# A change to a kernel

A Trainium2 kernel in raw Bass. Each change is traced through the code before it is run; then its result is given, and at the end why.

## The inputs

From the reference program:

~~~python
D_MODEL = 1024
BATCH = 1
SEQ = 512
DEPTH = 1
DEC_BATCH = 1
DEC_SEQ = 64
PAST_LEN = 512
CHUNK = 64
SSM_WIDTH = D_MODEL
SSM_GROUP = 16
SSM_GROUPS = SSM_WIDTH // SSM_GROUP
SSM_STATE = 64
N_HEADS = 16
HEAD_DIM = 64
N_KV_HEADS = 4
Q_PER_KV = N_HEADS // N_KV_HEADS
ATT_WIDTH = N_HEADS * HEAD_DIM
KV_WIDTH = N_KV_HEADS * HEAD_DIM
WINDOW = 128
WIN_CHUNKS = WINDOW // CHUNK
N_MEM = 256
X_HEADS = 4
X_HEAD_DIM = D_MODEL // X_HEADS
X_WIDTH = X_HEADS * X_HEAD_DIM
D_FF = 4 * D_MODEL
EPS = 1e-6
NEG_INF = -1e30
OFF_Q = SSM_WIDTH
OFF_K = OFF_Q + ATT_WIDTH
OFF_V = OFF_K + KV_WIDTH
OFF_GS = OFF_V + KV_WIDTH
OFF_GA = OFF_GS + D_MODEL
IN_WIDTH = OFF_GA + D_MODEL
kernel_name = "hybrid_s5_swa_streaming_step"
~~~

The reference program's inputs, by name, type and shape:

~~~text
x_prompt: float32 [1, 512, 1024]
x_sample: float32 [1, 64, 1024]
mem_prompt: float32 [1, 256, 1024]
cache_win_k: float32 [1, 1, 128, 4, 64]
cache_win_v: float32 [1, 1, 128, 4, 64]
state_ssm_re: float32 [1, 1, 64, 64]
state_ssm_im: float32 [1, 1, 64, 64]
cache_mem_k: float32 [1, 1, 256, 4, 256]
cache_mem_v: float32 [1, 1, 256, 4, 256]
norm_mix_pre: float32 [1, 1024]
norm_mix_post: float32 [1, 1024]
w_in: float32 [1, 1024, 4608]
ssm_a_re: float32 [1, 64, 64]
ssm_a_im: float32 [1, 64, 64]
ssm_log_dt: float32 [1, 64]
ssm_b_re: float32 [1, 64, 64, 16]
ssm_b_im: float32 [1, 64, 64, 16]
ssm_c_re: float32 [1, 64, 16, 64]
ssm_c_im: float32 [1, 64, 16, 64]
ssm_d: float32 [1, 1024]
w_glu: float32 [1, 1024, 1024]
attn_sinks: float32 [1, 16]
p_ssm: float32 [1, 1024, 1024]
p_att: float32 [1, 1024, 1024]
w_out: float32 [1, 1024, 1024]
norm_x_pre: float32 [1, 1024]
norm_x_post: float32 [1, 1024]
norm_mem: float32 [1, 1024]
w_xq: float32 [1, 1024, 1024]
w_xk: float32 [1, 1024, 1024]
w_xv: float32 [1, 1024, 1024]
w_xo: float32 [1, 1024, 1024]
norm_ff_pre: float32 [1, 1024]
norm_ff_post: float32 [1, 1024]
w_ff1: float32 [1, 1024, 4096]
w_ff2: float32 [1, 4096, 1024]
~~~

## The kernel

This version passes the check below. Parts that the changes do not touch are left out, as marked.

~~~python
import math
from contextlib import ExitStack
import concourse.bass as bass
from concourse import mybir
F32 = mybir.dt.float32
F32R = mybir.dt.float32r
I32 = mybir.dt.int32
ACT = mybir.ActivationFunctionType
ALU = mybir.AluOpType
AX = mybir.AxisListType
P = 128
D = 1024
# ... lines 13 to 22 left out
SB = 4
NB = TT // SB
NBP = TP // SB
# ... lines 26 to 55 left out
def build(nc, a):
    ds = bass.ds
    ctx = ExitStack()
    with ctx:
# ... lines 60 to 106 left out
        sq = at(N0, "sq", [P, 2, TT])
        raw = at(N0 + 2 * TT * 4, "raw", [P, 2, TT])
# ... lines 109 to 129 left out
        xd = nxt("xd", [P, 2, 2, 2, SB, 16])
        xm = nxt("xm", [P, 2, PB, 32])
        zm = [nxt("zm0", [P, 2, PB, SB + 1, 16])]
# ... lines 133 to 140 left out
        prod = nxt("prod", [P, 2, PB, SB + 1, 16])
# ... lines 142 to 148 left out
        zm.append(nxt("zm1", [P, 2, PB, SB + 1, 16]))
        zm.append(nxt("zm2", [P, 2, PB, SB + 1, 16]))
# ... lines 151 to 156 left out
        fb = at(N0 + 4 * TT * 4, "fb", [P, 2, SB, PAIRS])
        npwi = at(N0 + 4 * TT * 4 + 1024, "npwi", [P, 5, PAIRS])
        thl = at(N0 + 4 * TT * 4 + 1664, "thl", [P, 3, PAIRS])
        earg = raw
# ... lines 161 to 263 left out
        def by_time(ap):
            return ap.rearrange("p (s c) -> p c s", s=SB)
# ... lines 266 to 291 left out
        in_l = sem("in_l")
        raw_ready = sem("raw_ready")
# ... lines 294 to 398 left out
        out22_done = sem("out22_done")
# ... lines 400 to 481 left out
        def z_block(k, m):
            return z[:, 4 * k:4 * k + 4, :].rearrange("p k (s c) -> p k c s", s=SB)[:, :, NB // 2 * m:NB // 2 * m + NB // 2, :]
        def timed(tile):
            return tile[:].rearrange("p k (c s) -> p k c s", s=SB)
# ... lines 486 to 508 left out
        def last_at(q, p):
            return out22_done, 3 + 4 * (q - 1) + p + 1
# ... lines 511 to 533 left out
        IN_X0, IN_ATT, IN_Y, IN_Y2, IN_MIX, IN_FF = (8 * n for n in range(6))
# ... lines 535 to 540 left out
        def _(sp):
# ... lines 542 to 582 left out
            def inputs_by_time(m):
                for b in range(2):
                    for q in range(SB):
# ... lines 586 to 588 left out
            def outputs_by_channel(m):
                sp.wait_ge(y_stored, 16 * (m + 1))
                for b in range(2):
                    for jj in range(2):
                        for g in range(2):
                            r = 64 * b + 32 * jj + 16 * g
                            sp.dma_start(z[r:r + 16, m, :].rearrange("k (s c) -> k s c", s=SB),
# ... lines 596 to 613 left out
            for t0, name in ((T_PATT, "p_att"), (T_GLU, "w_glu"), (T_PSSM, "p_ssm"), (T_WOUT, "w_out"), (T_XK, "w_xk"),
                             (T_XV, "w_xv"), (T_XQ, "w_xq"), (T_XO, "w_xo")):
                for j in range(8):
# ... lines 617 to 671 left out
                    if t0 == T_WOUT and j == 4:
                        sp.wait_ge(in_l, IN_MIX + KT)
# ... lines 674 to 735 left out
        def _(pool):
# ... lines 737 to 768 left out
            def in_table(m):
                if m:
                    pool.wait_ge(tab_ps, 2 * m - 1)
                sh = [P, PB, SB, 16]
                for c, (f0, f1, op) in enumerate(((0, 1, ALU.subtract), (1, 0, ALU.add))):
                    for i, (f, b) in enumerate(((f0, 0), (f1, 1))):
                        fa = fb[:, f, :, ds(PB * m, PB)].rearrange("p s j -> p j s").unsqueeze(3).broadcast_to(sh)
                        ba = btab[:, b, :, ds(PB * m, PB)].rearrange("p k j -> p j k").unsqueeze(2).broadcast_to(sh)
                        last = g.tensor_tensor(prod[:, i, :, 0:SB, :], fa, ba, ALU.mult)
                    seq(last)
                    halves = [prod[:, i, :, 0:SB, :].rearrange("p (b j) s k -> p b j (s k)", b=2) for i in range(2)]
                    g.tensor_tensor(xd[:, c].rearrange("p j b s k -> p b j (s k)"), halves[0], halves[1], op).then_inc(x_tab, 1)
                    pool.wait_ge(x_tab, 2 * m + c + 1)
            def out_table(m):
                if m >= 3:
                    pool.wait_ge(y_ps, m - 2)
                zb = zm[m % 3]
                sh = [P, PB, SB + 1, 16]
                sets = (((pw[:, 0], 0), (pw[:, 1], 1), ALU.subtract), ((npwi[:], 0), (pw[:, 0], 1), ALU.subtract))
                for c, (f0, f1, op) in enumerate(sets):
                    for i, (f, b) in enumerate((f0, f1)):
                        fa = f[:, :, ds(PB * m, PB)].rearrange("p s j -> p j s").unsqueeze(3).broadcast_to(sh)
                        ca = ctab[:, b, ds(PB * m, PB), :].unsqueeze(2).broadcast_to(sh)
                        last = g.tensor_tensor(prod[:, i], fa, ca, ALU.mult)
                    seq(last)
                    last = g.tensor_tensor(zb[:, c], prod[:, 0], prod[:, 1], op)
                    if c == 0:
                        seq(last)
                last.then_inc(tab_ready, 1)
                pool.wait_ge(tab_ready, m + 1)
            def e_table(m):
                if m >= 2:
                    pool.wait_ge(h_ready, m - 1)
                pool.wait_ge(trig_ready, m + 1)
                e0 = earg[:, 0].rearrange("p (j c) -> p j c", j=PB)
                e1 = earg[:, 1].rearrange("p (j c) -> p j c", j=PB)
                g.tensor_tensor(ei[m % 2][:], e0, e1, ALU.mult).then_inc(e_ready, 1)
                pool.wait_ge(e_ready, m + 1)
            pool.wait_ge(disc_v, TURNS_READY)
            pool.wait_ge(st_cp, 3)
            pool.wait_ge(in_h, KT)
            phase_args(0)
            pool.wait_ge(disc_v, FACTORS_READY)
            for m in range(PAIRS // PB):
                in_table(m)
                if m >= 2:
                    phase_args(m)
                out_table(m)
                e_table(m)
                if m == 0:
                    phase_args(1)
            pool.wait_ge(evac_act, 20)
            pool.wait_ge(h_ready, 7)
            for half in range(2):
                there = slice(64 - 64 * half, 128 - 64 * half)
                g.tensor_copy(kx[64 * half:64 * half + 64], z[there, 16:18, :]).then_inc(kx_ready, 1)
                pool.wait_ge(kx_ready, half + 1)
            pool.wait_ge(gemm_done, T_PATT)
            for par in range(2):
                last = g.memset(sc[1][:, par::2, 64 * par:64 * par + 64], -1e30)
            last.then_inc(sc_cleared, 1)
            pool.wait_ge(va_cp, 2)
            for half in range(2):
                there = slice(64 - 64 * half, 128 - 64 * half)
                g.tensor_copy(ksx[64 * half:64 * half + 64], ks[there]).then_inc(kx_ready, 1)
                pool.wait_ge(kx_ready, half + 3)
            for n in range(9):
                pool.wait_ge(rden_ready, n + 1)
                if n:
                    pool.wait_ge(inv_ps, n)
                g.tensor_copy(rdenx[:], rden[:, n % 2, :].unsqueeze(2).broadcast_to([P, 8, HD])).then_inc(rdenx_ready, 1)
            pool.wait_ge(in_h, IN_Y + 1)
            pool.wait_ge(gemm_done, T_PATT + 1)
            for name, first, second, op in (("S1", z_block(0, 1), z_block(1, 1), ALU.subtract),
                                            ("S2", timed(zsum["S1"]), z_block(0, 0), ALU.subtract),
                                            ("S4", z_block(1, 0), timed(zsum["S2"]), ALU.add),
                                            ("S3", z_block(0, 0), z_block(0, 1), ALU.subtract)):
                if name in ("S2", "S4"):
                    pool.wait_ge(sum_ready, 1 if name == "S2" else 2)
                g.tensor_tensor(timed(zsum[name]), first, second, op).then_inc(sum_ready, 1)
            def glu_combine(n):
                ra, rb = glu_raw(n)
                def free(name):
                    if n:
                        pool.wait_ge(wl_done, glu_operand_at(n - 1, name))
                for e in range(2):
                    t = T_GLU + 2 + 2 * n + e
                    pool.wait_ge(w_loaded[raw_slot(t)], 16 * raw_uses(t))
                free("T3")
                g.tensor_tensor(glu_source(n, "T3"), rb[:, 4:8, :], rb[:, 0:4, :], ALU.add).then_inc(comb_ready, 1)
                free("T2")
                pool.wait_ge(comb_ready, glu_comb_at(n, "T3"))
                g.tensor_tensor(glu_source(n, "T2"), glu_source(n, "T3"), ra[:, 0:4, :], ALU.add).then_inc(comb_ready, 1)
                g.tensor_tensor(rb[:, 0:4, :], rb[:, 0:4, :], ra[:, 0:4, :], ALU.add).then_inc(comb_ready, 1)
# ... lines 863 to 870 stand in the diff
                ra, rb = pair_raw(p)
                t = T_FF + 16 * q + 2 * p
                def free(name):
                    if p:
                        pool.wait_ge(wl_done, operand_at(q, p - 1, name))
                    elif q > 1:
                        pool.wait_ge(wl_done, operand_at(q - 1, 3, name))
                def block(name):
                    return operand_source(p, name)
                for e in range(2):
                    pool.wait_ge(w_loaded[raw_slot(t + e)], 16 * raw_uses(t + e))
                free("T3")
                g.tensor_tensor(block("T3"), rb[:, 4:8, :], rb[:, 0:4, :], ALU.add).then_inc(comb_ready, 1)
                free("T2")
                pool.wait_ge(comb_ready, comb_at(q, p, "T3"))
                g.tensor_tensor(block("T2"), block("T3"), ra[:, 0:4, :], ALU.add).then_inc(comb_ready, 1)
                free("T1")
                g.tensor_tensor(block("T1"), rb[:, 0:4, :], ra[:, 0:4, :], ALU.add).then_inc(comb_ready, 1)
                free("T4")
                pool.wait_ge(comb_ready, comb_at(q, p, "T2"))
                g.tensor_tensor(block("T4"), block("T2"), ra[:, 4:8, :], ALU.add).then_inc(comb_ready, 1)
            for q in range(1, QUARTERS):
                for p in range(4):
                    combine(q, p)
            def gain(u, c):
                if c == 0:
                    pool.wait_ge(ssq_ready, u + 1)
                else:
                    pool.wait_ge(ff2_evac, 37 + u)
                g.tensor_tensor(o_tile(u, c), o_tile(u, 0) if c == 0 else s_tile(u), gff[:, 512 * c:512 * c + 512], ALU.mult) \
                 .then_inc(gained, 1)
            pool.wait_ge(gff_loaded, 16)
            for c in range(2):
                for u in range(4 - c):
                    gain(u, c)
                    if c and u == 0:
                        pool.wait_ge(th_ready, 1)
                        y = oh[0:TS].rearrange("p c x -> p (c x)")
                        g.tensor_tensor(y, y, x_row("h"), ALU.add).then_inc(yh_ready, 1)
        @block.scalar
        def _(act):
            seq = Chain(act, act_seq)
            s_ = nc.scalar
            def split_h(t, j):
                if isinstance(t, int):
                    w = raw_slot(t)
                    act.wait_ge(w_loaded[w], 16 * raw_uses(t))
                else:
                    w = j % 2
                    act.wait_ge(w_loaded[w], 8 * (t - w) + 16)
                if not isinstance(t, int):
                    act.wait_ge(gemm_done, t - 3)
                elif t >= T_FF + 16 and 8 <= (t - T_FF) % 16 < 11:
                    act.wait_ge(gemm_done, product_at((t - T_FF) // 16, 3, ("RA1", "T2", "T3")[(t - T_FF) % 16 - 8]))
                elif T_PSSM <= t < T_PSSM + 3:
                    act.wait_ge(gemm_done, glu_product_at(2, ("RA1", "T2", "T3")[t - T_PSSM]))
                elif t >= 4 and t != T_FF + 2:
                    act.wait_ge(gemm_done, g_count(t - 3))
                s_.activation(halves_of(t, j)[0][:], wraw[w][:], ACT.Copy).then_inc(wh_done, 1)
            def result(j):
                return gp[:, 2 * (j % 2):2 * (j % 2) + 2, 0:HT]
            def halves(ap):
                return ap.rearrange("p (h c) -> p h c", h=2)
            act.dma_start(gmix[:], a["norm_mix_pre"][0].partition_broadcast(P)).then_inc(gmix_loaded, 16)
            for i, name in enumerate(VEC_ROWS[0:4]):
                act.dma_start(vecs[8 * i:8 * i + 8, :], a[name][0].rearrange("(k c) -> k c", c=P)).then_inc(vecs_loaded, 16)
            act.wait_ge(ones_ready, 1)
            s_.activation(rms[:, 0, 0:1], eps[:], ACT.Sqrt)
            def row_root(i):
                n = tok[i][1]
                act.wait_ge(x_loaded[i], 16)
                seq(s_.activation(xsq[i][0:n, :], xin[0:n, i, :], ACT.Square, accum_out=xss[0:n, 0, i:i + 1]))
                s_.activation(xss[0:n, 1, i:i + 1], xss[0:n, 0, i:i + 1], ACT.Sqrt, bias=eps[0:n, 0:1], scale=1.0 / D) \
                  .then_inc(xr_ready, 1)
            def row_h(i):
                t0, n = tok[i]
                act.wait_ge(xnt_ps, i + 1)
                last = s_.activation(aH[:, :, t0:t0 + n].rearrange("p (b k) q -> p b k q", b=2),
                                     row_ps[i].rearrange("p b (k q) -> p b k q", k=4)[:, :, :, 0:n], ACT.Copy)
                last.then_inc(xh_done, 1) if i < 4 else last.then_inc(in_h, KT)
# ... lines 951 to 963 left out
            def cut_h(dst, src):
                n_raw[0] += 1
                act.wait_ge(raw_ready, n_raw[0])
                s_.activation(dst, src, ACT.Copy).then_inc(in_h, 1)
            def evac_z(t, j):
# ... lines 969 to 974 left out
                elif t < 2:
                    u = z[:, t, :].rearrange("p (s c) -> p c s", s=SB)
                    s_.activation(u[:, 0:64], gp[:, t, 0:256].rearrange("p (c s) -> p c s", s=SB), ACT.Copy)
                    s_.activation(u[:, 64:NB], gp[:, 2 + t, 0:320].rearrange("p (c s) -> p c s", s=SB), ACT.Copy) \
                      .then_inc(evac_act, 1)
                elif t < 8:
                    s_.activation(z[:, t, :].rearrange("p (s h c) -> p h c s", s=SB, h=2),
                                  result(j).rearrange("p h (c s) -> p h c s", s=SB), ACT.Copy).then_inc(evac_act, 1)
# ... lines 983 to 1048 left out
            def turned_loads(m):
# ... lines 1050 to 1052 left out
                for b in range(2):
                    for q in range(SB):
# ... lines 1055 to 1057 left out
            def xm_copy(m):
                act.wait_ge(x_tab, 2 * m + 2)
                for h in range(2):
                    r = slice(64 * h, 64 * h + 64)
                    last = s_.activation(xm[r, :, :, 16 * h:16 * h + 16].rearrange("p c w k -> p (c w) k"),
                                         xd[r, :, :, :, SB - 1, :].rearrange("p c j b k -> p (c j b) k"), ACT.Copy)
# ... lines 1064 to 1084 left out
            def evac_gate(t, j, n):
# ... lines 1086 to 1088 left out
                s_.activation(halves(sq[:, j % 2]), result(j), ACT.Copy).then_inc(evac_act, 1)
                act.wait_ge(evac_act, t + 1)
                act.dma_start(gates[ds(n, 1)].rearrange("o p c -> p (o c)"), sq[:, j % 2]).then_inc(gate_stored[j % 2], 16)
# ... lines 1092 to 1180 left out
            act.dma_start(gates[15], sq[:, 1]).then_inc(gate_stored[1], 16)
# ... lines 1182 to 1234 left out
            def glu_sigmoid(j):
                act.wait_ge(gemm_done, g_count(T_GLU + j + 1))
                s_.activation(halves(raw[:, j % 2]), result(j), ACT.Sigmoid).then_inc(evac_act, 1)
            def glu_cut_h(j):
                cut_h(aH[:, j, :], sq[:, j % 2])
            for j in range(8):
# ... lines 1241 to 1250 left out
                s_.activation(bH[:, j, :].rearrange("p (c s) -> p c s", s=SB), by_time(z[:, j, :]), ACT.Copy).then_inc(in_h, 1)
# ... lines 1252 to 1263 left out
            for n in range(3):
# ... lines 1265 to 1277 left out
                s_.activation(raw[:, 0, 0:HT], raw[:, 0, 0:HT], ACT.Sigmoid)
# ... lines 1279 to 1294 left out
                s_.activation(raw[:, 1], raw[:, 1], ACT.Sigmoid).then_inc(evac_act, 1)
# ... lines 1296 to 1301 left out
                s_.activation(raw[:, 0, HT:TT], PAIR_BANK[n % 2][0], ACT.Sigmoid).then_inc(out22_done, 1)
            glu_cut_h(7)
            glu_cut_h(6)
            for j in range(8):
# ... lines 1306 to 1308 left out
                cut_h(uH[:, j, 0:TT], raw[:, j % 2])
# ... lines 1310 to 1519 left out
            def out_22(q, p):
                act.wait_ge(gemm_done, product_at(q, p, "T4"))
                s_.activation(raw[:, 0, HT:TT], PAIR_BANK[p % 2][0], ACT.Relu).then_inc(out22_done, 1)
            def pair_square(q, p, e):
# ... lines 1524 to 1530 left out
                r = raw[:, 1] if e else raw[:, 0, 0:HT]
                seq(s_.activation(r, r, ACT.Relu))
                act.wait_ge(in_l, IN_FF + n - 2)
                s_.activation(sq[:, e], raw[:, e], ACT.Square).then_inc(raw_ready, 1)
                act.wait_ge(raw_ready, N_RAW + n)
                s_.activation(fH[:, 2 * p + e, 0:TT], sq[:, e], ACT.Copy).then_inc(in_h, 1)
            def sum_h(i):
# ... lines 1538 to 1540 left out
                src = (sq, raw, stmp, raw)[i - 1]
                dst = bH[:, 0:4, HT:TT] if i == 1 else sumH[(0, 1, 0, 2)[i - 1]][:]
                s_.activation(dst, four(src), ACT.Copy).then_inc(sumh_done, 1)
            for q in range(QUARTERS):
# ... lines 1545 to 1572 left out
                for j in range(0 if q else 8):
# ... lines 1574 to 1577 left out
                    act.wait_ge(in_l, IN_FF + 8 * q + j - 1)
                    s_.activation(sq[:, j % 2], raw[:, j % 2], ACT.Square).then_inc(raw_ready, 1)
                    act.wait_ge(raw_ready, N_RAW + 8 * q + j + 1)
                    s_.activation(fH[:, j, 0:TT], sq[:, j % 2], ACT.Copy).then_inc(in_h, 1)
# ... lines 1582 to 1601 left out
        def _(dve):
# ... lines 1603 to 1614 left out
            def cut_l(dst, src, h):
                n_in[0] += 1
                dve.wait_ge(in_h, n_in[0])
                v.tensor_tensor(dst, src, h, ALU.subtract).then_inc(in_l, 1)
# ... lines 1619 to 1638 left out
            def row_l(i):
# ... lines 1640 to 1645 left out
                last.then_inc(xl_done, 1) if i < 4 else last.then_inc(in_l, KT)
# ... lines 1647 to 1666 left out
            for t in range(8):
# ... lines 1668 to 1709 left out
                if t == 4:
# ... lines 1711 to 1719 left out
                    for s in range(SB):
                        n = SB - 1 - s
# ... lines 1722 to 1782 left out
            def last_gate():
# ... lines 1784 to 1786 left out
                v.tensor_copy(halves(sq[:, 1]), result(1)).then_inc(evac_act, 1)
# ... lines 1788 to 1854 left out
                    copy_narrow()
                dve.wait_ge(inv_cp, n + 1)
                dve.wait_ge(o_ps, n + 1)
                v.tensor_tensor(q4[:, :, ds(n, 1), :].rearrange("p r o c -> p r (o c)"),
                                sp_[:, 2, :].rearrange("p (r c) -> p r c", r=4), inv[:], ALU.mult).then_inc(att_done, 1)
            score(0, 0, 128)
            last_gate()
            score(1, 1, 64)
            for n in range(9):
                band_step(n, n % 2)
                if n == 7:
                    split_l(T_PATT + AHEAD, AHEAD)
            dve.wait_ge(state_stored, 16 * 8)
            for k in range(KT):
                cut_l(late(aL, k), late_slab(k), late(aH, k))
            def glu_operand_l(n, name):
                dve.wait_ge(wh_done, glu_operand_at(n, name))
                i, k0, k1 = glu_place(n, name)
                v.tensor_tensor(wL[i][:, k0:k1, :], glu_source(n, name), wH[i][:, k0:k1, :], ALU.subtract).then_inc(wl_done, 1)
            for j in range(8):
                if 1 <= j < 7:
                    split_l(T_PATT + j + AHEAD, j + AHEAD)
                if j == 7:
                    glu_operand_l(0, "RA")
                natural = "p (c s) -> p c s"
                if j:
                    cut_l(bL[:, j, :].rearrange(natural, s=SB), by_time(z[:, j, :]), bH[:, j, :].rearrange(natural, s=SB))
                dve.wait_ge(gsig_ready, j + 1)
                dve.wait_ge(gemm_done, T_PATT + j + 1)
                lower, upper = PATT_BANK[j]
                v.tensor_tensor(m1[:, j, 0:256], lower, gsig[:, j % 2, 0:256], ALU.mult)
                v.tensor_tensor(m1[:, j, 256:TT], upper, gsig[:, j % 2, 256:TT], ALU.mult).then_inc(evac_dve, 1)
                if j == 0:
                    cut_l(bL[:, j, :].rearrange(natural, s=SB), by_time(z[:, j, :]), bH[:, j, :].rearrange(natural, s=SB))
            def z_sum_l(name):
                dve.wait_ge(sumh_done, ("S2", "S1", "S3", "S4").index(name) + 1)
                high, low = (zsH[name], zsL[name]) if name == "S3" else (zsH[name][:], zsL[name][:])
                v.tensor_tensor(low, zsum[name][:], high, ALU.subtract).then_inc(suml_done, 1)
            def glu_gated(j):
                n = (j - 2) // 2
                if j < 2:
                    dve.wait_ge(evac_act, ACT_BEFORE[T_GLU] + j + 1)
                elif j % 2:
                    dve.wait_ge(evac_act, ACT_BEFORE[T_GLU] + 2 + n + 1)
                else:
                    dve.wait_ge(out22_done, n + 1)
                dve.wait_ge(in_l, n_in[0])
                v.tensor_tensor(sq[:, j % 2].rearrange(natural, s=SB), raw[:, j % 2].rearrange(natural, s=SB), by_time(z[:, j, :]),
                                ALU.mult).then_inc(raw_ready, 1)
            def glu_cut_l(j):
                cut_l(aL[:, j, :], sq[:, j % 2], aH[:, j, :])
            def glu_out_12(n):
                dve.wait_ge(*glu_kept_at(n, "p1"))
                dve.wait_ge(gemm_done, glu_product_at(n, "RA1"))
                dve.wait_ge(raw_ready, 2 * n + (2 if n else 1))
                v.tensor_tensor(raw[:, 0, 0:HT], PAIR_BANK[n % 2][1], p_1[:], ALU.add).then_inc(joined, 1)
            def glu_out_21(n):
                dve.wait_ge(*glu_kept_at(n, "p5"))
                dve.wait_ge(gemm_done, glu_product_at(n, "T3"))
                dve.wait_ge(raw_ready, 2 * n + 2)
                v.tensor_tensor(raw[:, 1, HT:TT], p_5[:], PAIR_BANK[n % 2][0], ALU.subtract).then_inc(joined, 1)
            def glu_out_11(n):
                dve.wait_ge(*glu_kept_at(n, "p16"))
                dve.wait_ge(gemm_done, glu_product_at(n, "RB1"))
                v.tensor_tensor(raw[:, 1, 0:HT], PAIR_BANK[n % 2][2], p_16[:], ALU.subtract).then_inc(joined, 1)
            z_sum_l("S2")
            glu_operand_l(0, "T2")
            z_sum_l("S1")
            glu_operand_l(0, "T1")
            glu_gated(0)
            glu_operand_l(0, "T3")
            glu_cut_l(0)
            z_sum_l("S3")
            glu_operand_l(0, "RB1")
            glu_operand_l(0, "T4")
            for n in range(3):
                if n:
                    glu_gated(2 * n + 1)
                    if n < 2:
                        glu_operand_l(n + 1, "RA")
# ... lines 1935 to 1941 stand in the diff
                if n == 0:
                    glu_gated(1)
                    glu_operand_l(1, "RA")
                    glu_cut_l(1)
                else:
                    glu_cut_l(2 * n)
                if n < 2:
                    glu_operand_l(n + 1, "T2")
                    glu_operand_l(n + 1, "T1")
                else:
                    split_l(T_PSSM + 1, 1)
                glu_out_21(n)
                if n < 2:
                    glu_operand_l(n + 1, "T3")
                glu_out_11(n)
                if n < 2:
                    glu_operand_l(n + 1, "RB1")
                    glu_operand_l(n + 1, "T4")
                else:
# ... lines 1961 to 1967 stand in the diff
                dve.wait_ge(gsig_ready, 8 + j + 1)
                dve.wait_ge(gemm_done, g_count(T_PSSM + j + 1))
                v.tensor_tensor(halves(sq[:, j % 2]), result(j), halves(gsig[:, j % 2]), ALU.mult).then_inc(evac_dve, 1)
                dve.wait_ge(evac_dve, 8 + j + 1)
                dve.wait_ge(in_l, n_in[0])
                v.tensor_tensor(raw[:, j % 2], sq[:, j % 2], m1[:, j, :], ALU.add).then_inc(raw_ready, 1)
                n_in[0] += 1
                dve.wait_ge(in_h, n_in[0])
                v.tensor_tensor(uH[:, j, TT:TT + TS], raw[:, j % 2, TP:TT], uH[:, j, TP:TT], ALU.subtract)
                v.tensor_tensor(uL[:, j, :], raw[:, j % 2, 0:TP], uH[:, j, 0:TP], ALU.subtract).then_inc(in_l, 1)
            def mem_scale(i):
                dve.wait_ge(mn_ready, i + 1)
                seq(v.reciprocal(memss[:, 4 + i:5 + i], memss[:, 2 + i:3 + i]))
                v.tensor_scalar(memn[i][:], memr[i][:], memss[:, 4 + i:5 + i], None, ALU.mult).then_inc(memr_used, 1)
            def mem_cut(i):
                dve.wait_ge(mmh_done, i + 1)
                for k in range(KT):
                    c = slice(i * P, (i + 1) * P)
                    last = v.scalar_tensor_tensor(mmL[:, k, c], sp_[:, 2 + k // 4, (k % 4) * P:(k % 4 + 1) * P],
                                                  gains[:, 8 * G_MEM + k:8 * G_MEM + k + 1], mmH[:, k, c],
                                                  ALU.mult, ALU.subtract)
                last.then_inc(mml_done, 1)
            def out_gain(g, c, u):
                if c == 0:
                    dve.wait_ge(ss0_ready, 5 * g + (5 if u == "h" else u + 1))
                else:
                    dve.wait_ge(ss1_ready, 5 * g + ROWS.index(u) + 1)
                src = out_tile(g, c, u)
                v.tensor_tensor(o_row(g, u)[:, 512 * c:512 * c + 512], src, (g1, g3)[g][0:src.shape[0], 512 * c:512 * c + 512], ALU.mult) \
                 .then_inc(og_ready, 1)
            def half_sum(g, c):
                dve.wait_ge(xo_unit, 8 * g + (1 if c == 0 else 7))
                ps = OUT_BANK[g][c]["h"]
                if (g, c) == (1, 1):
                    dve.wait_ge(half_copied, 1)
                else:
                    seq(v.tensor_copy(half_s[g][c][0:TS], ps[TS:P]))
                v.tensor_tensor(half_s[g][c][0:TS], half_s[g][c][0:TS], ps[0:TS], ALU.add).then_inc(hc_ready, 1)
            def row_x2(g, u, n):
                dve.wait_ge(r3_ready, 5 * g + n)
                seq(v.reciprocal(stat(4, u), stat(3, u)))
                dve.wait_ge(og_ready, 10 * g + {0: 6, 1: 7, "h": 8, 2: 9, 3: 10}[u])
                v.scalar_tensor_tensor(x_row(u), o_row(g, u), stat(4, u), x_row(u), ALU.mult, ALU.add).then_inc(x2_ready, 1)
            def row_xn(g, u, n):
                dve.wait_ge(r4_ready, 5 * g + n)
                seq(v.reciprocal(stat(7, u), stat(6, u)))
                rows = row_tokens(u)[1]
                v.scalar_tensor_tensor(o_row(g, u), x_row(u), stat(7, u), (g2, g4)[g][0:rows], ALU.mult, ALU.mult) \
                 .then_inc(xnr_ready, 1)
            def rows_l(g, u, n):
                dve.wait_ge(bh_done, 5 * g + n)
                t0, rows = row_tokens(u)
                yH, yL = ((aH, aL), (bH, bL))[g]
                v.tensor_tensor(yL[:, :, t0:t0 + rows].rearrange("p (b k) q -> p b k q", b=2),
                                ROW_BANKS[g][u].rearrange("p b (k q) -> p b k q", k=4)[:, :, :, 0:rows],
                                yH[:, :, t0:t0 + rows].rearrange("p (b k) q -> p b k q", b=2), ALU.subtract).then_inc(bl_done, 1)
            mem_scale(0)
            mem_scale(1)
            for j in range(4):
                split_l(T_WOUT + j + AHEAD, j + AHEAD)
                if j in (1, 3):
                    mem_cut(j // 2)
            half_sum(0, 0)
            dve.wait_ge(post_gain_loaded, 16)
            for u in range(4):
                out_gain(0, 0, u)
            split_l(T_WOUT + 4 + AHEAD, 4 + AHEAD)
            split_l(T_XK, 0)
            out_gain(0, 0, "h")
            split_l(T_XK + 1, 1)
            out_gain(0, 1, 0)
            dve.wait_ge(res_loaded, 32)
            row_x2(0, 0, 1)
            out_gain(0, 1, 1)
            half_sum(0, 1)
            row_x2(0, 1, 2)
            dve.wait_ge(pre_gain_loaded, 16)
            row_xn(0, 0, 1)
            out_gain(0, 1, "h")
            out_gain(0, 1, 2)
# ... lines 2048 to 2201 left out
            def pair_low(q, p, e):
                j = 2 * p + e
                dve.wait_ge(in_h, n_in[0] + 8 * q + 2 * p + 2 - e)
                v.tensor_tensor(fH[:, j, TT:TT + TS], sq[:, e, TP:TT], fH[:, j, TP:TT], ALU.subtract)
                v.tensor_tensor(fL[:, j, :], sq[:, e, 0:TP], fH[:, j, 0:TP], ALU.subtract).then_inc(in_l, 1)
            def out_12(q, p):
                dve.wait_ge(*kept_at(q, p, "p1"))
                dve.wait_ge(gemm_done, product_at(q, p, "RA1"))
                dve.wait_ge(raw_ready, N_RAW + 8 * q + 2 * p)
                v.tensor_tensor(raw[:, 0, 0:HT], PAIR_BANK[p % 2][1], p_1[:], ALU.add).then_inc(joined, 1)
            def out_21(q, p):
                dve.wait_ge(*kept_at(q, p, "p5"))
                dve.wait_ge(gemm_done, product_at(q, p, "T3"))
                v.tensor_tensor(raw[:, 1, HT:TT], p_5[:], PAIR_BANK[p % 2][0], ALU.subtract).then_inc(joined, 1)
            def out_11(q, p):
                dve.wait_ge(*kept_at(q, p, "p16"))
                dve.wait_ge(gemm_done, product_at(q, p, "RB1"))
                v.tensor_tensor(raw[:, 1, 0:HT], PAIR_BANK[p % 2][2], p_16[:], ALU.subtract).then_inc(joined, 1)
            def a_block(m, k, low):
                return (bL if low else bH)[:, 4 * k:4 * k + 4, HT * m:HT * m + HT]
            def form_sums(step):
                s1r, s3r = four(sq), four(raw)
                if step == 0:
                    dve.wait_ge(in_l, IN_FF + 8)
# ... lines 2226 to 2252 left out
            for q in range(QUARTERS):
# ... lines 2254 to 2282 left out
                for j in range(0 if q else 8):
                    t = T_FF + 16 * q + j
                    dve.wait_ge(gemm_done, g_count(t + 1))
                    if j >= 2:
                        dve.wait_ge(raw_ready, N_RAW + 8 * q + j - 1)
                    if q == 0 and j < 4:
                        v.tensor_scalar(raw[:, j % 2, 0:256], FIRST[j][:, 0:256], 0.0, None, ALU.max)
                        v.tensor_scalar(raw[:, j % 2, 256:TT], SECOND[j][:, 0:320], 0.0, None, ALU.max).then_inc(evac_dve, 1)
                    else:
                        v.tensor_scalar(halves(raw[:, j % 2]), pair(j), 0.0, None, ALU.max).then_inc(evac_dve, 1)
# ... lines 2293 to 2295 left out
                    v.tensor_tensor(fH[:, j, TT:TT + TS], sq[:, j % 2, TP:TT], fH[:, j, TP:TT], ALU.subtract)
                    v.tensor_tensor(fL[:, j, :], sq[:, j % 2, 0:TP], fH[:, j, 0:TP], ALU.subtract).then_inc(in_l, 1)
# ... lines 2298 to 2318 left out
        def _(pe):
            mm = nc.tensor.matmul
            tr = nc.tensor.transpose
            def gemm(t, j, xh, xl, free, ready=None, cols=((0, HT), (HT, HT)), middle=None, later=None):
# ... lines 2323 to 2326 left out
                for k in range(KT):
# ... lines 2328 to 2331 left out
                    if ready is not None:
                        pe.wait_ge(in_l, ready + (in_order(k) if ready == IN_Y2 else k + 1))
# ... lines 2334 to 2344 left out
            def second_half(t):
# ... lines 2346 to 2348 left out
                for n, (k, w, y) in enumerate(products):
                    if t == 0 and n == 2 * KT:
                        pe.wait_ge(in_l, IN_X0 + KT)
# ... lines 2352 to 2428 left out
            def local_kernel(m):
# ... lines 2430 to 2432 left out
                for j in range(PB):
                    r = slice(32 * j, 32 * j + 32)
                    mm(sp_[r, 0, T0:T0 + CH], xm[:, 0, 2 * (j % 2) + j // 2, :], zm[m % 3][:, 0, j, 0:SB, :].rearrange("p s k -> p (s k)"),
# ... lines 2436 to 2439 left out
                for j in range(PB):
                    r = slice(32 * j, 32 * j + 32)
                    last = mm(sp_[r, 0, T0:T0 + CH], xm[:, 1, 2 * (j % 2) + j // 2, :], zm[m % 3][:, 1, j, 0:SB, :].rearrange("p s k -> p (s k)"),
# ... lines 2443 to 2456 left out
            def states_of(m, first, regions):
                for c in range(2):
                    for b, g in regions:
                        for jj in range(2):
                            r, o = slice(64 * g, 64 * g + 64), slice(64 * jj, 64 * jj + 64)
                            last = mm(sp_[o, 2 * b + g, Y0:Y0 + NB],
                                      zm[m % 3][r, c, 2 * b + jj, 1:SB + 1, :].rearrange("p s k -> p (s k)"),
# ... lines 2464 to 2582 left out
            def patt_half(j, h, part=slice(0, 2)):
# ... lines 2584 to 2588 left out
                for done, group in ((eh_ready if h == 0 else in_h, ((wH[j % 4], xh), (wL[j % 4], xh))),
                                    (el_ready if h == 0 else in_l, ((wH[j % 4], xl),)))[part]:
# ... lines 2591 to 2663 left out
            def glu_free(n):
                pe.wait_ge(*glu_join_at(n, "11"))
                pe.wait_ge(out22_done, n + 1)
# ... lines 2667 to 2703 left out
            for j in range(8):
                free = None if j < 2 else (evac_dve, 8 + j - 1)
                gemm(T_PSSM + j, j, aH, aL, free, IN_Y2 if j == 0 else None)
# ... lines 2707 to 2736 left out
            for i in range(4):
                pe.wait_ge(wl_done, w_count(T_WOUT + i + 1))
                for kk, u in [(kk, u) for kk in range(2) for u in ("h", 0, 3, 1, 2)] if i < 3 else [(kk, u) for u in UNITS for kk in range(2)]:
                    k = 2 * i + kk
                    if u == "h":
                        pe.wait_ge(in_l, IN_MIX + k + 1)
# ... lines 2743 to 3016 left out
            def ff2(q, c):
# ... lines 3018 to 3030 left out
                for i in range(1 if (q, c) == (3, 1) else 4):
# ... lines 3032 to 3035 left out
                    for kk, n in order:
                        k, u = 2 * i + kk, UNITS[n]
                        if c == 0 and (n == 0 or i == 3):
                            pe.wait_ge(in_l, IN_FF + 8 * q + k + (2 if q and k % 2 == 0 else 1))
# ... lines 3040 to 3085 left out
~~~

## The check

Each version is built for the chip and then run in the instruction-level simulator with its race detector on. The run must end, and the outputs must be finite and agree with the reference within bounds. A version can fail by a data race, a semaphore race, a deadlock, NaN or inf, wrong values, a read of memory that it has not written, or a refusal by the build. The simulator fills memory that was never written with NaN and refuses most reads of bytes that still belong to an earlier tile.

## Change 1, to the kernel above

~~~diff
--- before.py
+++ after.py
@@ -863,8 +863,19 @@
                 free("T4")
                 pool.wait_ge(comb_ready, glu_comb_at(n, "T2"))
                 g.tensor_tensor(glu_source(n, "T4"), glu_source(n, "T2"), ra[:, 4:8, :], ALU.add).then_inc(comb_ready, 1)
-            for n in range(3):
-                glu_combine(n)
+            def glu_gated(n):
+                j = 2 + 2 * n
+                natural = "p (c s) -> p c s"
+                pool.wait_ge(out22_done, n + 1)
+                pool.wait_ge(in_l, IN_Y2 + j + 1)
+                g.tensor_tensor(sq[:, 0].rearrange(natural, s=SB), raw[:, 0].rearrange(natural, s=SB), by_time(z[:, j, :]),
+                                ALU.mult).then_inc(raw_ready, 1)
+            glu_combine(0)
+            glu_combine(1)
+            glu_gated(0)
+            glu_combine(2)
+            glu_gated(1)
+            glu_gated(2)
             pool.wait_ge(x2_stored, 16)
             pool.wait_ge(xnr_ready, 10)
             def combine(q, p):
@@ -1935,7 +1946,6 @@
                     else:
                         split_l(T_PSSM, 0)
                     glu_cut_l(2 * n + 1)
-                    glu_gated(2 * n)
                 else:
                     z_sum_l("S4")
                 glu_out_12(n)
@@ -1961,7 +1971,6 @@
                     split_l(T_PSSM + 2, 2)
             glu_gated(7)
             glu_cut_l(7)
-            glu_gated(6)
             glu_cut_l(6)
             for j in range(8):
                 split_l(T_PSSM + j + AHEAD, j + AHEAD)
~~~

### Trace

**Step 1. The diff, in order.**
- Pool hunk: `for n in range(3): glu_combine(n)` becomes combine(0), combine(1), gated(0), combine(2), gated(1), gated(2). The new `glu_gated(n)` handles j = 2, 4, 6. It waits on `out22_done` and `in_l`, reads `raw[:, 0]` and `z[:, j, :]`, writes `sq[:, 0]` and increments `raw_ready`.
- DVE hunk 1: `glu_gated(2 * n)` is removed for n = 1, 2 (j = 2, 4).
- DVE hunk 2: `glu_gated(6)` is removed between `glu_cut_l(7)` and `glu_cut_l(6)`.

**Step 2. Waits that left with the removed calls.** For even j ≥ 2, DVE ran `dve.wait_ge(out22_done, n + 1)` with n = (j-2)//2, so 1, 2, 3, and then `dve.wait_ge(in_l, n_in[0])`. The Pool version waits for `out22_done` 1, 2, 3, the same values. DVE calls `glu_cut_l` in the order 0, 1, 3, 2, 5, 4, 7, 6, and `in_l` stands at IN_Y2 = 24 before them. After cuts 0, 1, 3 it is 27; after 2, 5 it is 29; after 4, 7 it is 31. Pool asks for 24 + j + 1 = 27, 29, 31, which are exactly the old values of `n_in[0]`.

**Step 3. Is `sq[:, 0]` free when Pool writes it?** For j = 2 its last content is the product of gate 0. ACT reads it in `glu_cut_h(0)` and DVE in `glu_cut_l(0)`. The latter waits on `in_h`, which ACT increments after its read, and then increments `in_l`. Reaching 27 therefore covers both readers. For j = 4, 29 covers cut 2; for j = 6, 31 covers cut 4.

**Step 4. Is `raw[:, 0]` complete when Pool reads it?** The upper half is ACT's `raw[:, 0, HT:TT]` sigmoid with `.then_inc(out22_done, 1)`. The lower half is ACT's `raw[:, 0, 0:HT]` sigmoid, which has no increment. It precedes, on ACT, the `raw[:, 1]` sigmoid that increments `evac_act`. DVE's gated(3) waits for that `evac_act` value, then cut 3 raises `in_l` to 27, so Pool inherits the order. ACT is also a strict FIFO, and the `out22_done` instruction stands later in its code. Gates 4 and 6 follow the same path through gates 5 and 7.

**Step 5. Are the `z` bytes ready for Pool?** Pool itself has already read `z_block(0, ..)` and `z_block(1, ..)`, which are slabs 0 to 7, for S1 to S4 behind `in_h` IN_Y + 1 and `gemm_done` T_PATT + 1. Slabs 2, 4 and 6 lie in that range, and DVE and ACT only read z in the printed GLU code.

**Step 6. Can `raw[:, 0]` be overwritten while Pool still reads?** Formerly DVE's own gate came first. Now `glu_out_12(n)` runs `dve.wait_ge(raw_ready, 2 * n + (2 if n else 1))`.
- n = 0: 1, met by gate 0.
- n = 1: 4, met by gates 0, 1, 3 and Pool's gate 2.
- n = 2: 6, which adds gate 5 and Pool's gate 4.

The write to `raw[:, 0, 0:HT]` thus waits for Pool. After gate 6 comes the PSSM loop with writes to `sq[:, 0]` and `raw[:, 0]`. Before it, `glu_cut_l(6)` waits for `in_h` 32, raised by ACT's cut 6 only after `raw_ready` 8, which Pool's gate 6 supplies. ACT's rewrite of the upper half has its waits in left-out lines; any route through `joined` of `glu_out_12` or through ACT's own `cut_h` still includes the gate.

**Step 7. Two engines now increment `raw_ready` for the gates. Can a count be met by the wrong one?** The sequence is D0, D1, D3, P2, D5, P4, D7, P6.
- D3 to P2: Pool needs `in_l` 27, after D3, `cut_h(3)` and cut 3.
- P2 to D5: DVE waits for `raw_ready` 4 in `glu_out_12(1)` before gate 5.
- D5 to P4: `in_l` 29.
- P4 to D7: `raw_ready` 6 in `glu_out_12(2)`.
- D7 to P6: `in_l` 31.
- P6 to the PSSM increments: cut 6 through `in_h`.

Each pair is ordered by a completion wait, so every value has one source. ACT's `cut_h` with counts 3 and 4 still finds gates 3 and 2.

**Step 8. Does DVE read Pool's result too early?** `glu_cut_l(2)` waits for `in_h`, raised after ACT's copy, which waited for `raw_ready` 4. The same holds for 4 and 6.

**Step 9. Can Pool's blocking gates deadlock?** combine(1) needs `wl_done` for the n = 0 operands; DVE issues all six of these before or at the start of its loop: RA, T2, T1, T3, RB1, T4. It is before gated(0), so DVE's n = 0 trip, which uses T2, T1, T3, RB1 and T4 of unit 1, is fed.

gated(0) needs `in_l` 27. DVE's n = 1 trip first does gate 3 and `glu_operand_l(2, "RA")`, then cut 3. Does RA of unit 2 need combine(2), which stands behind gated(0)? The combine lines only read `ra`; they write T3, T2, `rb[:, 0:4, :]` and T4. RA therefore needs the load, not combine(2). The unit 2 operands T2 and later come after `glu_out_12(1)` on DVE, by which time Pool has passed gated(0).

combine(2) needs `wl_done` of unit 1, done in the n = 0 trip. gated(1) needs `in_l` 29, from DVE's n = 2 trip, whose predecessors need only combine(2). gated(2) needs 31 after gate 7; `glu_out_12(2)` needs only P4. No cycle shows.

ACT's order inside its n loop is left out. A high half of T2 for unit 2 placed before `cut_h(3)` would close a cycle. DVE's matching order puts RA, cut 3, cut 2, then T2, which gives no sign of it, but the line is not seen.

**Step 10. Legality and neighbours.** GpSimd touches only SBUF here; all three tensors are SBUF, fp32, with P partitions and equal [P, c, s] views. `sq`, `raw`, `by_time`, `z`, `IN_Y2` and `out22_done` are defined in the outer function. Pool's neighbours write weight blocks, so no Pool instruction reads what another Q7 core has just written; the Trainium skill warns of that case only across partitions. `n_in` is not advanced by a gate, so DVE's counts stay. The PSUM accesses do not move.

**Step 11. Weighing.** Data order, semaphore order and values close as far as the printed lines go. The riskiest new access is Pool's read of `raw[:, 0]` against DVE's next `glu_out_12`, closed by `dve.wait_ge(raw_ready, 2 * n + (2 if n else 1))`. The remaining risk is a deadlock through ACT's unseen order. The forecast is a pass.

Verdict before the run: it passes the check (chance of passing: 85 in 100).

### Result

The version passed the check. It also gave the right result on a Trainium2 chip.

## Why change 1 passed

A near version failed with a semaphore race:

~~~text
SemaphoreRace: Activation (I-2194) waits for semaphore $138 raw_ready >= 3, which can be met by DVE (I-4401) (incremented it to 3) and also by Pool (I-995) (incremented it to 4): on hardware the wait may pass after either.
~~~

From that version to this one:

~~~diff
--- before.py
+++ after.py
@@ -868,5 +868,5 @@
                 natural = "p (c s) -> p c s"
                 pool.wait_ge(out22_done, n + 1)
-                pool.wait_ge(in_l, IN_Y2 + j)
+                pool.wait_ge(in_l, IN_Y2 + j + 1)
                 g.tensor_tensor(sq[:, 0].rearrange(natural, s=SB), raw[:, 0].rearrange(natural, s=SB), by_time(z[:, j, :]),
                                 ALU.mult).then_inc(raw_ready, 1)
~~~

The delicate place is `raw_ready`, which DVE and Pool now both increment. ACT's `cut_h` takes one count per gate, in the order 0, 1, 3, 2, 5, 4, 7, 6, so its wait for 3 must mean DVE's gate 3 and its wait for 4 Pool's gate 2.

`IN_Y2` is 24. In the near version Pool's gate 2 waited for `in_l` 26, which DVE reaches after cuts 0 and 1. Nothing then ordered Pool's increment after DVE's gate 3 or after ACT's wait for 3. The message reports this: the wait `raw_ready >= 3` can be met by DVE's increment to 3 and by Pool's to 4.

With `pool.wait_ge(in_l, IN_Y2 + j + 1)` the value is 27. That needs `glu_cut_l(3)`, which waits for ACT's `cut_h` of gate 3, itself behind `raw_ready` 3. Gates 4 and 6 wait likewise for 29 and 31, after cuts 5 and 7. In the other direction `glu_out_12` waits for `raw_ready` 4 and 6 before DVE's gates 5 and 7.

The deciding rule, that an increment which a wait does not count but which could also meet it must be ordered after that wait or after the increments it counts, fits the message; the counts come from the code.

The trace in hindsight. The forecast was right. Step 7 decided it, with the counts of step 2: `in_l` 27, 29 and 31 order DVE's gates 3, 5 and 7 before Pool's gates 2, 4 and 6, and `raw_ready` 4 and 6 order the way back. Step 9 rested on ACT's order inside its n loop, which is left out, and step 6 on ACT's unseen waits before it rewrites the upper half of `raw[:, 0]`. The pass shows that neither doubt becomes a deadlock or a reported race; the chip run adds a right result.

To carry over. When part of a series of increments moves to another engine while a third engine waits for each count, check for every handover that the new engine's wait value includes the preceding increment or its consumer's wait; here one count less on `in_l` was a semaphore race.
